# A change to a kernel

A Trainium2 kernel in Tile. Each change is traced through the code before it is run; then its result is given, and at the end why.

## The inputs

From the reference program:

~~~python
D_MODEL = 1024
BATCH = 1
SEQ = 256
DEPTH = 2
N_MIXERS = 4
GROUP_W = D_MODEL // N_MIXERS
HEAD_DIM = 64
N_HEADS = GROUP_W // HEAD_DIM
D_FF = 2816
FFN_RESID = 0.5
SC_WIDTH = 3
CHUNK = 128
CM_WIDTH = 31
RANK_W = 32
RANK_A = 32
RANK_G = 64
A_COLS = 3 * GROUP_W
B_COLS = 2 * GROUP_W
C_COLS = 3 * GROUP_W + RANK_W + RANK_A + RANK_G
D_COLS = 2 * GROUP_W
IN_COLS = A_COLS + B_COLS + C_COLS + D_COLS
RMS_EPS = 1e-6
LN_EPS = 1e-5
GN_EPS = 1e-5 * HEAD_DIM
kernel_name = "hybrid_headgroup_conv_gmlp_rwkv7_conformer"
_first_inputs = setup_inputs
_narrow_inputs = setup_inputs
~~~

The reference program's inputs, by name, type and shape:

~~~text
x: float32 [1, 256, 1024]
ffn1_pre_g: float32 [2, 1024]
ffn1_w_gate: float32 [2, 1024, 2816]
ffn1_w_up: float32 [2, 1024, 2816]
ffn1_w_down: float32 [2, 2816, 1024]
ffn1_post_g: float32 [2, 1024]
mix_pre_g: float32 [2, 1024]
w_in: float32 [2, 1024, 2688]
sc_conv_w: float32 [2, 3, 256]
sg_ln_w: float32 [2, 256]
sg_ln_b: float32 [2, 256]
sg_w: float32 [2, 4, 128, 128]
sg_b: float32 [2, 4, 128]
rk_mu: float32 [2, 896]
rk_w0: float32 [2, 256]
rk_w_up: float32 [2, 32, 256]
rk_a0: float32 [2, 256]
rk_a_up: float32 [2, 32, 256]
rk_g_up: float32 [2, 64, 256]
rk_k_k: float32 [2, 256]
rk_k_a: float32 [2, 256]
rk_r_k: float32 [2, 4, 64]
rk_ln_w: float32 [2, 256]
rk_ln_b: float32 [2, 256]
cm_conv_w: float32 [2, 31, 256]
cm_conv_b: float32 [2, 256]
cm_ln_w: float32 [2, 256]
cm_ln_b: float32 [2, 256]
w_out: float32 [2, 1024, 1024]
mix_post_g: float32 [2, 1024]
ffn2_pre_g: float32 [2, 1024]
ffn2_w_gate: float32 [2, 1024, 2816]
ffn2_w_up: float32 [2, 1024, 2816]
ffn2_w_down: float32 [2, 2816, 1024]
ffn2_post_g: float32 [2, 1024]
~~~

## The kernel

This version passes the check below. Parts that the changes do not touch are left out, as marked.

~~~python
import math
from contextlib import ExitStack
import concourse.bass as bass
import concourse.tile as tile
from concourse import bass_utils, mybir
from concourse.masks import make_identity
from concourse._compat import with_exitstack
F32 = mybir.dt.float32
F32R = mybir.dt.float32r
U8 = mybir.dt.uint8
AF = mybir.ActivationFunctionType
ALU = mybir.AluOpType
P = 128
L = 2
D = 1024
F = 2816
NB = 2
KT = D // P
NG = F // 256
RMS_EPS = 1e-6
LN_EPS = 1e-5
GN_EPS = 64e-5
Q = 0.5 * math.exp(-0.5)
GROUPS = [("rk", 512), ("vl", 384), ("z", 512), ("ca", 512), ("gb", 256), ("uv", 512)]
COLS = {}
# ... lines 26 to 31 left out
NCOLS = _n
C1 = 10
C2 = 4
F1 = 8
F2 = 4
@with_exitstack
def trunk_kernel(ctx: ExitStack, tc: tile.TileContext, a, out):
    nc = tc.nc
    const = ctx.enter_context(tc.tile_pool(name="const", bufs=1))
    wp = ctx.enter_context(tc.tile_pool(name="wp", bufs=14))
    rawp = ctx.enter_context(tc.tile_pool(name="rawp", bufs=4))
    act = ctx.enter_context(tc.tile_pool(name="act", bufs=1))
    work = ctx.enter_context(tc.tile_pool(name="work", bufs=2))
    ps = ctx.enter_context(tc.tile_pool(name="ps", bufs=2, space=bass.MemoryType.PSUM))
    def acc_bank(name):
        return ps.tile([P, 512], F32, name=name, tag="acc", bufs=4)
    def mm_bank(name):
        return ps.tile([P, 512], F32, name=name, tag="mm", bufs=2)
    def tp_bank(name):
        return ps.tile([P, 512], F32, name=name, tag="tp", bufs=2)
    def later(dst, src):
        tc.keep_in_program_order(nc.sync.dma_start(dst, src))
    x = [act.tile([P, D], F32, name=f"x{b}") for b in range(NB)]
    par = const.tile([P, L, NCOLS], F32, name="par")
    g0 = const.tile([P, KT], F32, name="g0")
    xt0 = [[work.tile([P, 4, P], F32, name="xt0", tag="f2", bufs=F2) for h in range(2)] for b in range(NB)]
    def load_xt(b, h):
        later(xt0[b][h], a["xT"][b, h])
    load_xt(0, 0)
    later(g0, a["g0"])
    ident = const.tile([P, P], F32, name="ident")
    make_identity(nc, ident)
    mhalf = const.tile([P, 4], F32, name="mhalf")
    nc.gpsimd.memset(mhalf, -0.5)
    warm = const.tile([P, 1], F32, name="warm")
    nc.scalar.activation(out=warm, in_=mhalf[:, 0:1], func=AF.Silu)
    ones = const.tile([P, P], F32, name="ones")
    nc.vector.memset(ones, 1.0)
    def keep_warm(n):
        bank = mm_bank("warm")
        for _ in range(n):
            tc.keep_in_program_order(nc.tensor.matmul(bank[:, 0:P], lhsT=ones, rhs=ones, start=True, stop=True))
    keep_warm(7)
    masks = const.tile([P, 3, P], U8, name="masks")
    eye = const.tile([P, 8, 16], F32, name="eye")
    upper = const.tile([P, 2], F32, name="upper")
    hind = const.tile([P, 8], F32, name="hind")
    bones = const.tile([P, P], F32, name="bones")
    dpar = const.tile([P, L, 8], F32, name="dpar")
    def late_constants():
        mraw = work.tile([P, 3, P], mybir.dt.int32, name="mraw", tag="c2", bufs=C2)
        later(mraw, a["masks"])
        nc.vector.tensor_copy(masks, mraw)
        later(eye, a["eye"])
        later(upper, a["upper"])
        later(hind, a["hind"])
        later(bones, a["bones"])
        for l in range(L):
            for d0, name, n, f in ((0, "w0", 4, 0.5), (4, "ka", 2, 0.5), (6, "ka", 2, -0.5)):
                c0 = COLS[name][0]
                nc.gpsimd.tensor_scalar(out=dpar[:, l, d0:d0 + n], in0=par[:, l, c0:c0 + n], scalar1=f, scalar2=0.0,
                                        op0=ALU.mult, op1=ALU.add)
    def col(l, name, j=0, n=1):
        c0 = COLS[name][0] + j
        return par[:, l, c0:c0 + n]
    wcount = [0]
    W2 = {0, 1, 2, 4, 9}
    def split(src, shared, pin=False):
        n = src.shape[-1]
        raw = rawp.tile([P, 1024], F32, name="raw", tag="raw")
        nc.sync.dma_start(raw[:, 0:n], src)
        tag = shared
        if shared == "mix":
            tag = "w2" if wcount[0] % 12 in W2 else "w"
            wcount[0] += 1
        nb = 10 if tag == "w2" else 14
        hi = wp.tile([P, 1024], F32R, name="whi", tag=tag, bufs=nb)
        lo = wp.tile([P, 1024], F32R, name="wlo", tag=tag, bufs=nb)
        i0 = nc.scalar.copy(hi[:, 0:n], raw[:, 0:n])
        i1 = nc.vector.tensor_tensor(out=lo[:, 0:n], in0=raw[:, 0:n], in1=hi.bitcast(F32)[:, 0:n], op=ALU.subtract)
        if pin:
            tc.keep_in_program_order(i0)
            tc.keep_in_program_order(i1)
        return hi, lo
    def mm3(dst, sh, sl, hi, lo, c0, n, start, stop):
        nc.tensor.matmul(dst, lhsT=sh, rhs=hi[:, c0:c0 + n], start=start, stop=False)
        nc.tensor.matmul(dst, lhsT=sh, rhs=lo[:, c0:c0 + n], start=False, stop=False)
        nc.tensor.matmul(dst, lhsT=sl, rhs=hi[:, c0:c0 + n], start=False, stop=stop)
    def rsqrt(src, n, mul, eps, name):
        r = work.tile([P, 4], F32, name=name, tag=name, bufs=4)
        nc.gpsimd.tensor_scalar(out=r[:, 0:n], in0=src, scalar1=mul, scalar2=eps, op0=ALU.mult, op1=ALU.add)
        nc.gpsimd.tensor_tensor(out=r[:, 0:n], in0=r[:, 0:n], in1=mhalf[:, 0:n], op=ALU.pow)
        return r
    def rms(ss, eps, name):
        r = work.tile([P, 1], F32, name=name, tag=name, bufs=4)
        nc.gpsimd.tensor_scalar(out=r, in0=ss[:, 0:1], scalar1=ss[:, 1:2], scalar2=eps, op0=ALU.add, op1=ALU.add)
        nc.gpsimd.tensor_tensor(out=r, in0=r, in1=mhalf[:, 0:1], op=ALU.pow)
        return r
    def prenorm_steps(l, b, gname):
        if first_x:
            xh, xl = first_x[b]
        else:
            xh = act.tile([P, KT, P], F32R, name=f"xh{b}")
            xl = act.tile([P, KT, P], F32R, name=f"xl{b}")
        g = col(l, gname, 0, 8)
        xg = {}
        def turn(h, pin=False):
            tp = tp_bank("xT")
            for k in range(4):
                kk = 4 * h + k
                t = nc.tensor.transpose(tp[:, k * P:(k + 1) * P], x[b][:, kk * P:(kk + 1) * P], ident)
                if pin:
                    tc.keep_in_program_order(t)
            xg[h] = work.tile([P, 4, P], F32, name="xg", tag="f2", bufs=F2)
            v = nc.vector.tensor_tensor(out=xg[h], in0=tp.rearrange("p (k t) -> p k t", k=4),
                                    in1=g[:, 4 * h:4 * h + 4].unsqueeze(2).broadcast_to([P, 4, P]), op=ALU.mult)
            if pin:
                tc.keep_in_program_order(v)
        def parts(h):
            sl = slice(4 * h, 4 * h + 4)
            nc.scalar.copy(xh[:, sl, :], xg[h])
            nc.vector.tensor_tensor(out=xl[:, sl, :], in0=xg[h], in1=xh.bitcast(F32)[:, sl, :], op=ALU.subtract)
        def stats():
            sqs = work.tile([P, 512], F32, name="sqs", tag="f2", bufs=F2)
            ss = work.tile([P, 2], F32, name="ss", tag="ss", bufs=4)
            for h in range(2):
                nc.scalar.activation(out=sqs, in_=x[b][:, 512 * h:512 * h + 512], func=AF.Square, scale=1.0 / 32,
                                     accum_out=ss[:, h:h + 1])
            r = rms(ss, RMS_EPS, "rpre")
            return xh, xl, r[:, 0:1]
        return turn, parts, stats
    def prenorm(l, b, gname, pin=False):
        turn, parts, stats = prenorm_steps(l, b, gname)
        for h in range(2):
            turn(h, pin)
            parts(h)
        return stats()
    def postnorm(b, banks, gp, half):
        sqs = work.tile([P, 512], F32, name="sqs", tag="f2", bufs=F2)
        ss = work.tile([P, 2], F32, name="ss", tag="ss", bufs=4)
        pt = [work.tile([P, 512], F32, name="pt", tag="f2", bufs=F2) for h in range(2)]
        for h in range(2):
            nc.scalar.activation(out=sqs, in_=banks[h], func=AF.Square, scale=(2.0 if half else 1.0) / 32,
                                 accum_out=ss[:, h:h + 1])
            nc.vector.tensor_tensor(out=pt[h], in0=banks[h], in1=gp[:, 512 * h:512 * h + 512], op=ALU.mult)
        r = rms(ss, (4.0 if half else 1.0) * RMS_EPS, "rpost")
        for h in range(2):
            hs = slice(512 * h, 512 * h + 512)
            nc.vector.scalar_tensor_tensor(out=x[b][:, hs], in0=pt[h], scalar=r, in1=x[b][:, hs],
                                           op0=ALU.mult, op1=ALU.add)
    def load_gp(idx):
        gp = act.tile([P, D], F32, name="gp")
        later(gp, a["post_g"][idx:idx + 1, :].broadcast_to([P, D]))
        return gp
    def first_parts(b, h):
        if h == 0:
            first_x[b] = [act.tile([P, KT, P], F32R, name=f"{n}{b}") for n in ("xh", "xl")]
        xh, xl = first_x[b]
        for k in range(4):
            kk = 4 * h + k
            tc.keep_in_program_order(
                nc.scalar.activation(out=xh[:, kk, :], in_=xt0[b][h][:, k, :], func=AF.Copy, scale=g0[:, kk:kk + 1]))
            tc.keep_in_program_order(
                nc.vector.scalar_tensor_tensor(out=xl[:, kk, :], in0=xt0[b][h][:, k, :], scalar=g0[:, kk:kk + 1],
                                               in1=xh.bitcast(F32)[:, kk, :], op0=ALU.mult, op1=ALU.subtract))
    first_x = {}
    def ffn(l, f, nxt, first):
        src = a["ffn"][l, f]
        X = nxt["X"]
# ... lines 201 to 203 left out
        def prep_gu(i):
            gu[i] = []
            for u in range(2):
                raw = src[3 * i + u]
                for h in range(2):
                    gu[i].append(split(raw[h], "mix"))
        def prep_dn(i):
            raw = src[3 * i + 2]
            dn[i] = [split(raw[h], "mix") for h in range(2)]
        def begin():
            banks = [mm_bank("pgu") for b in range(NB)]
            raws, parts = [], []
            for q in range(4):
                raws.append(rawp.tile([P, 1024], F32, name="raw", tag="raw"))
# ... lines 218 to 220 left out
                parts.append([wp.tile([P, 1024], F32R, name=n, tag=tag, bufs=nb) for n in ("whi", "wlo")])
            gu[0] = parts
            def half(q, c):
                cs = slice(512 * c, 512 * c + 512)
                hi, lo = parts[q]
                later(raws[q][:, cs], src[q // 2][q % 2][:, cs])
                tc.keep_in_program_order(nc.scalar.copy(hi[:, cs], raws[q][:, cs]))
                tc.keep_in_program_order(
                    nc.vector.tensor_tensor(out=lo[:, cs], in0=raws[q][:, cs], in1=hi.bitcast(F32)[:, cs],
                                            op=ALU.subtract))
            def run(b, k):
                xh, xl = first_x[b]
                hi, lo = parts[k // 2]
                mm3(banks[b], xh[:, k, :], xl[:, k, :], hi, lo, (k % 2) * 512, 512, k == 0, k == KT - 1)
# ... lines 235 to 268 left out
        def GU(b, i):
            xh, xl, r = X[b]
            pg = mm_bank("pgu")
            for k in range(KT):
                hi, lo = gu[i][k // 2]
                mm3(pg, xh[:, k, :], xl[:, k, :], hi, lo, (k % 2) * 512, 512, k == 0, k == KT - 1)
            gate(b, i, pg)
        def gate(b, i, pg):
            r = X[b][2]
            s = work.tile([P, 256], F32, name="silu", tag="f1", bufs=F1)
            nc.scalar.activation(out=s, in_=pg[:, 0:256], func=AF.Silu, scale=r)
            h = work.tile([P, 256], F32, name="h", tag="f1", bufs=F1)
            nc.vector.scalar_tensor_tensor(out=h, in0=pg[:, 256:512], scalar=r, in1=s, op0=ALU.mult, op1=ALU.mult)
            hs[b, i] = h
        def TR(b, i):
            h = hs.pop((b, i))
            tp = tp_bank("hTp")
            for j in range(2):
                nc.tensor.transpose(tp[:, j * P:(j + 1) * P], h[:, j * P:(j + 1) * P], ident)
            hh = work.tile([P, 256], F32R, name="hh", tag="f1", bufs=F1)
            hl = work.tile([P, 256], F32R, name="hl", tag="f1", bufs=F1)
            nc.scalar.copy(hh, tp[:, 0:256])
            nc.vector.tensor_tensor(out=hl, in0=tp[:, 0:256], in1=hh.bitcast(F32), op=ALU.subtract)
            hT[b, i] = (hh, hl)
        def DN(b, i):
            if accs[b] is None:
                accs[b] = [acc_bank(f"dn{b}_{h}") for h in range(2)]
            hh, hl = hT.pop((b, i))
            order = [(j, h) for j in range(2) for h in range(2)]
            if i == NG - 1:
                order = [(j, h) for h in range(2) for j in range(2)]
            for j, h in order:
                hi, lo = dn[i][j]
                js = slice(j * P, (j + 1) * P)
                mm3(accs[b][h], hh[:, js], hl[:, js], hi, lo, 512 * h, 512, i == 0 and j == 0,
                    i == NG - 1 and j == 1)
        def finish(b):
            postnorm(b, accs[b], gp, True)
            nxt["start"](b)
        if first:
            begin()
            TR(0, 0)
            TR(1, 0)
        else:
            prep_gu(0)
            GU(0, 0)
# ... lines 315 to 342 left out
            DN(1, i - 1)
        finish(0)
        DN(1, NG - 1)
        finish(1)
    def mix(l, nxt):
        gp = load_gp(3 * l + 1)
        X = nxt["X"]
        lora = act.tile([P, 768], F32, name="lora")
        later(lora, a["lora"][l])
        sgw = act.tile([P, 4, P], F32, name="sgw")
        later(sgw, a["sgw"][l])
        sgln = act.tile([P, 512], F32, name="sgln")
        later(sgln, a["sgln"][l:l + 1, :].broadcast_to([P, 512]))
        nc.gpsimd.affine_select(out=sgw, in_=sgw, pattern=[[0, 4], [1, P]], compare_op=ALU.is_ge,
                                fill=0.0, base=0, channel_multiplier=-1)
        def zero_tile(shape, name):
            t = wp.tile(shape, F32, name=name, tag="w2", bufs=10)
            nc.gpsimd.memset(t, 0.0)
            return t
        PB = [zero_tile([P, 4, 2, P], f"PB{b}") for b in range(NB)]
        PK = [zero_tile([P, 4, 2, P], f"PK{b}") for b in range(NB)]
        XM = zero_tile([P, NB, 4, P], "XM")
        XT = wp.tile([P, NB, 4, P], F32, name="XT", tag="w2", bufs=10)
        yh = [wp.tile([P, 8, P], F32R, name=f"yh{b}", tag="w2", bufs=10) for b in range(NB)]
        yl = [wp.tile([P, 8, P], F32R, name=f"yl{b}", tag="w2", bufs=10) for b in range(NB)]
        for t in yh + yl:
            nc.gpsimd.memset(t.bitcast(F32)[:, 0, 0:1], 0.0)
        def emit_y(b, m, src, from_psum=False):
            sl = slice(2 * m, 2 * m + 2)
            nc.scalar.copy(yh[b][:, sl, :], src)
            nc.vector.tensor_tensor(out=yl[b][:, sl, :], in0=src, in1=yh[b].bitcast(F32)[:, sl, :], op=ALU.subtract)
        W = {}
        def prep(g, tag="w"):
            n = GROUPS[g][1]
            ps_ = []
            kper = 4 if n > 256 else 8
            for u in range(KT // kper):
                raw = a["win_" + GROUPS[g][0]][l, u]
                for s in range(2):
                    ps_.append(split(raw[s], tag))
            W[g] = (ps_, kper // 2)
        def proj(g, b):
            n = GROUPS[g][1]
            xh, xl, r = X[b]
            pairs, kp = W[g]
            pg = mm_bank("pin")
            for k in range(KT):
                hi, lo = pairs[k // kp]
                mm3(pg[:, 0:n], xh[:, k, :], xl[:, k, :], hi, lo, (k % kp) * n, n, k == 0, k == KT - 1)
            return pg
        def t256(name):
            return work.tile([P, 256], F32, name=name, tag="f1", bufs=F1)
        def c256(name):
            return work.tile([P, 256], F32, name=name, tag="c1", bufs=C1)
        pc = [act.tile([P, 11, P + 1], F32, name=f"pc{b}") for b in range(NB)]
        nc.gpsimd.memset(pc[0][:, 0:7, 0:1], 0.0)
        R = [dict() for _ in range(NB)]
        def c_in(b):
            r = X[b][2]
            for g, n, j0, nj in ((0, 512, 0, 4), (1, 384, 4, 3)):
                pg = proj(g, b)
                ptok = work.tile([P, 512], F32, name="ptok", tag="f2", bufs=F2)
                nc.scalar.activation(out=ptok[:, 0:n], in_=pg[:, 0:n], func=AF.Copy, scale=r)
                tp = tp_bank("pcT")
                for j in range(nj):
                    nc.tensor.transpose(tp[:, j * P:(j + 1) * P], ptok[:, j * P:(j + 1) * P], ident)
                nc.scalar.copy(pc[b][:, j0:j0 + nj, 1:P + 1], tp[:, 0:nj * P].rearrange("p (j t) -> p j t", j=nj))
            if b == 0:
                nc.gpsimd.tensor_copy(pc[1][:, 0:7, 0:1], pc[0][:, 0:7, P:P + 1])
        def c_prep(b):
            S = R[b]
            pcb = pc[b]
            for j0, nj in ((4, 3), (0, 4)):
                diff = work.tile([P, nj, P], F32, name="diff", tag="c2", bufs=C2)
# ... lines 417 to 424 left out
            lt = work.tile([P, P], F32, name="lt", tag="c1", bufs=C1)
            nc.scalar.activation(out=lt[0:32, :], in_=pcb[0:32, 6, 1:P + 1], func=AF.Tanh)
            nc.scalar.copy(lt[32:64, :], pcb[32:64, 6, 1:P + 1])
            nc.scalar.activation(out=lt[64:P, :], in_=pcb[64:P, 6, 1:P + 1], func=AF.Tanh, scale=0.5)
            nc.vector.tensor_scalar(out=lt[64:P, :], in0=lt[64:P, :], scalar1=0.5, scalar2=0.5,
                                    op0=ALU.mult, op1=ALU.add)
            wa = acc_bank("wa")
            gb_ = acc_bank("gx")
            for q in range(6):
                dst = wa[:, q * P:(q + 1) * P] if q < 4 else gb_[:, (q - 4) * P:(q - 3) * P]
                nc.tensor.matmul(dst, lhsT=lora[:, q * P:(q + 1) * P], rhs=lt, start=True, stop=True)
            th = work.tile([P, 4, P], F32, name="th", tag="c2", bufs=C2)
            for j in range(4):
                nc.scalar.activation(out=th[:, j, :], in_=wa[:, j * P:(j + 1) * P], func=AF.Tanh, scale=0.5,
                                     bias=dpar[:, l, j:j + 1])
            c = work.tile([P, 2, P + 1], F32, name="c", tag="c1", bufs=C1)
            nc.gpsimd.memset(c[:, :, 0:1], 0.0)
            for j in range(2):
                nc.vector.tensor_tensor_scan(out=c[:, j, 1:P + 1], data0=th[:, j, :], data1=ones, initial=0.0,
                                             op0=ALU.add, op1=ALU.add)
            cb = work.tile([P, 4], F32, name="cb", tag="cb")
            nc.vector.tensor_scalar(out=cb[:, 0:2], in0=c[:, :, 64], scalar1=Q, scalar2=None, op0=ALU.mult)
            nc.vector.tensor_scalar(out=cb[:, 2:4], in0=c[:, :, 64], scalar1=-Q, scalar2=None, op0=ALU.mult)
            ep = work.tile([P, 2, P + 1], F32, name="ep", tag="c1", bufs=C1)
            em = work.tile([P, 2, P + 1], F32, name="em", tag="c1", bufs=C1)
# ... lines 450 to 453 left out
            edge = work.tile([P, 2], F32, name="edge", tag="edge")
            nc.vector.tensor_copy(edge, ep[:, :, P] if b == 0 else em[:, :, 0])
            S["edge"] = edge
            AT, BT = pcb[:, 7:9, 1:P + 1], pcb[:, 9:11, 1:P + 1]
            kk = work.tile([P, 2, P], F32, name="kk", tag="c1", bufs=C1)
            for j in range(2):
                nc.scalar.activation(out=kk[:, j, :], in_=kT[:, j, :], func=AF.Copy, scale=col(l, "kk", j))
            sq = work.tile([P, 2, P], F32, name="sq", tag="c1", bufs=C1)
# ... lines 462 to 465 left out
            inv = work.tile([P, 4], F32, name="inv", tag="inv")
            nc.vector.tensor_scalar(out=inv, in0=gb_[:, 256:260], scalar1=1e-24, scalar2=None, op0=ALU.max)
            nc.vector.reciprocal(out=inv, in_=inv)
            inv64 = c256("inv64")
            nc.vector.tensor_copy(inv64.rearrange("p (h d) -> p h d", h=4),
                                  inv.unsqueeze(2).broadcast_to([P, 4, 64]))
            invT = acc_bank("invT")
            for j in range(2):
                nc.tensor.transpose(invT[:, j * P:(j + 1) * P], inv64[:, j * P:(j + 1) * P], ident)
            gT = work.tile([P, 2, P], F32, name="gT", tag="c1", bufs=C1)
            nc.scalar.copy(gT, gb_[:, 0:256].rearrange("p (j t) -> p j t", j=2))
            S["gT"] = gT
            nc.vector.scalar_tensor_tensor(out=BT, in0=th[:, 2:4, :], scalar=1.0, in1=kk, op0=ALU.add, op1=ALU.mult)
# ... lines 479 to 484 left out
            k2 = work.tile([P, 2, P], F32, name="k2", tag="c1", bufs=C1)
# ... lines 486 to 489 left out
            rkk = work.tile([P, 2, P], F32, name="rkk", tag="c1", bufs=C1)
# ... lines 491 to 496 left out
            S["AR"] = [pcb[:, j:j + 8:7, 1:P + 1] for j in range(2)]
            tp = acc_bank("vtp")
            for j in range(2):
                nc.tensor.transpose(tp[:, j * P:(j + 1) * P], vT[:, j, :], ident)
            nc.tensor.matmul(tp[:, 256:512], lhsT=bones, rhs=rkk.rearrange("p j t -> p (j t)"),
                             start=True, stop=True)
            vt = c256("vt")
            nc.scalar.copy(vt, tp[:, 0:256])
            S["vt"] = vt
            nc.vector.tensor_tensor(out=vT, in0=tp[:, 256:512].rearrange("p (j t) -> p j t", j=2), in1=vT,
                                    op=ALU.mult)
            if b == 0:
                tb = acc_bank("btp")
                for j in range(2):
                    for i in range(2):
                        q = 2 * j + i
                        nc.tensor.transpose(tb[:, q * P:(q + 1) * P], (BT, kT)[i][:, j, :], ident)
                bt = work.tile([P, 4, P], F32, name="bt", tag="c2", bufs=C2)
                nc.scalar.copy(bt, tb.rearrange("p (q t) -> p q t", q=4))
                S["bt"] = bt
        def hp(h):
            return slice(64 * (h % 2), 64 * (h % 2) + 64)
        mP = masks[:, 0:2, :].unsqueeze(1).broadcast_to([P, 2, 2, P])
        def c_pair(b):
            S = R[b]
            BK, AR = (S["B"], S["K"]), S["AR"]
            for i, dst in ((0, PB[b]), (1, PK[b])):
                pp = [acc_bank("pp0"), acc_bank("pp1")]
                for j in range(2):
                    for e in range(2):
                        nc.tensor.matmul(pp[e][:, j * 256:(j + 1) * 256], lhsT=BK[i][hp(e), j, :],
                                         rhs=AR[j][hp(e)], start=True, stop=True)
                dv = dst.rearrange("p (j e) i t -> p j e i t", e=2)
                for e in range(2):
                    nc.vector.copy_predicated(out=dv[:, :, e], mask=mP,
                                              data=pp[e].rearrange("p (h i t) -> p h i t", h=2, i=2))
        DC = act.tile([P, 8, 32], F32, name="DC")
        def c_diag(b):
            for q in range(4):
                sl = slice(32 * q, 32 * q + 32)
                (nc.gpsimd.tensor_copy if q % 2 else nc.scalar.copy)(DC[sl, 4 * b:4 * b + 4, :], PB[b][sl, :, 1, sl])
        def c_base():
            AS = work.tile([P, 16, 2, 16], F32, name="AS", tag="c2", bufs=C2)
            nc.vector.transpose(AS.rearrange("p t u s -> p (t u s)"),
                                DC.rearrange("p k (u t) -> p t k u", u=2).unsqueeze(4)
                                .broadcast_to([P, 16, 8, 2, 2]))
            A = work.tile([P, 16, 16], F32, name="A16", tag="c1", bufs=C1)
            nc.vector.scalar_tensor_tensor(out=A.rearrange("p s t -> p t s"), in0=AS[:, :, 0, :], scalar=upper[:, 0:1],
                                           in1=AS[:, :, 1, :], op0=ALU.mult, op1=ALU.add)
            xs = work.tile([P, 8, 16], F32, name="xs", tag="c1", bufs=C1)
            nc.gpsimd.tensor_copy(xs, eye)
            for i in range(15):
                m = i // 2 + 1
                n = 15 - i
                t = work.tile([P, 64], F32, name="xt", tag="xt", bufs=2)
                t = t[:, 0:m * n].rearrange("p (m n) -> p m n", m=m)
                mul = nc.vector.tensor_tensor(out=t, in0=xs[:, 0:m, i:i + 1].broadcast_to([P, m, n]),
                                              in1=A[:, i:i + 1, i + 1:16].broadcast_to([P, m, n]), op=ALU.mult)
                if i:
                    tc.keep_in_program_order(mul)
                add = nc.vector.tensor_tensor(out=xs[:, 0:m, i + 1:16], in0=xs[:, 0:m, i + 1:16], in1=t,
                                              op=ALU.add)
                tc.keep_in_program_order(add)
            xw = work.tile([P, 8, 2, 16], F32, name="xw", tag="c1", bufs=C1)
            for u in range(2):
                tc.keep_in_program_order(
                    nc.vector.tensor_scalar(out=xw[:, :, u, :], in0=xs, scalar1=upper[:, u:u + 1], scalar2=None,
                                            op0=ALU.mult))
            for q in range(4):
                sl = slice(32 * q, 32 * q + 32)
                o = XM[sl, :, :, sl].rearrange("p b h (u m c) -> p m (b h) u c", u=2, m=8)
                end = nc.vector.transpose(o, xw[sl].rearrange("p m u r -> p (m u r)"))
                tc.keep_in_program_order(end)
            for b in range(NB):
                R[b]["Xm"], R[b]["XT"] = XM[:, b], XT[:, b]
                tx(b)
            return end
        def tx(b):
            S = R[b]
            tp = acc_bank("xtp")
            for h in range(4):
                nc.tensor.transpose(tp[:, h * P:(h + 1) * P], S["Xm"][:, h, :], ident)
            nc.scalar.copy(S["XT"], tp.rearrange("p (h t) -> p h t", h=4))
        def c_z(b):
            S = R[b]
            zp = acc_bank("zp")
            for h in range(4):
                nc.tensor.matmul(zp[:, h * P:(h + 1) * P], lhsT=PB[b][:, h, 1, :], rhs=S["Xm"][:, h, :],
                                 start=True, stop=True)
            z = work.tile([P, 4, P], F32, name="zz", tag="c2", bufs=C2)
            nc.scalar.copy(z, zp.rearrange("p (h t) -> p h t", h=4))
            S["z"] = z
        def c_w(b, i):
            S = R[b]
            w = acc_bank("wps")
            last = i == 6
            for h in range(4):
                if last:
                    nc.tensor.matmul(w[:, h * P:(h + 1) * P], lhsT=S["z"][:, h, :], rhs=S["XT"][:, h, :],
                                     start=True, stop=True)
                else:
                    nc.tensor.matmul(w[:, h * P:(h + 1) * P], lhsT=S["XT"][:, h, :], rhs=S["z"][:, h, :],
                                     start=True, stop=True)
            wv = w.rearrange("p (h t) -> p h t", h=4)
            if last:
                nc.scalar.copy(S["XT"][0:64, :, 64:P], wv[0:64, :, 64:P])
                return
            if i == 4:
                nc.vector.copy_predicated(out=S["Xm"], mask=masks[:, 2:3, :].broadcast_to([P, 4, P]), data=wv)
            else:
                for q in (32, 96):
                    nc.scalar.copy(S["Xm"][q:q + 32, :, q - 32:q], wv[q:q + 32, :, q - 32:q])
            tx(b)
        def own(bank):
            return bank.rearrange("p (j a d) -> p j a d", j=2, a=4)[:, :, 0::3, :]
        def c_level(i):
            for b in range(NB):
                c_z(b)
            for b in range(NB):
                c_w(b, i)
        def c_u(b, S0):
            S = R[b]
            vt = S["vt"]
            xp = acc_bank("x0")
            for h in range(4):
                j = h // 2
                reg = xp[:, h * P:(h + 1) * P]
                nc.tensor.matmul(reg, lhsT=PK[b][:, h, 1, :], rhs=vt[:, j * P:(j + 1) * P], start=True,
                                 stop=S0 is None)
                if S0 is not None:
                    nc.tensor.matmul(reg, lhsT=S["A"][:, j, :], rhs=S0[:, j, :], start=False, stop=True)
            x0 = c256("x0s")
            nc.scalar.copy(x0.rearrange("p (j e d) -> p j e d", j=2, e=2), own(xp))
            up = acc_bank("u")
            for h in range(4):
                j = h // 2
                nc.tensor.matmul(up[:, h * P:(h + 1) * P], lhsT=S["XT"][:, h, :], rhs=x0[:, j * P:(j + 1) * P],
                                 start=True, stop=True)
            u = c256("us")
            nc.scalar.copy(u.rearrange("p (j e d) -> p j e d", j=2, e=2), own(up))
            S["u"] = u
        def c_state():
            S = R[0]
            sp = acc_bank("sp")
            step = work.tile([P, 2], F32, name="step", tag="edge2")
            nc.vector.tensor_tensor(out=step, in0=S["edge"], in1=R[1]["edge"], op=ALU.mult)
            for j in range(2):
                js = slice(j * P, (j + 1) * P)
                nc.tensor.matmul(sp[:, js], lhsT=S["bt"][:, 2 * j, :], rhs=S["u"][:, js], start=True, stop=False)
                nc.tensor.matmul(sp[:, js], lhsT=S["bt"][:, 2 * j + 1, :], rhs=S["vt"][:, js], start=False, stop=True)
            S0 = work.tile([P, 2, P], F32, name="S0", tag="c1", bufs=C1)
            nc.gpsimd.memset(S0, 0.0)
            for h in range(4):
                j, cs = h // 2, slice(64 * (h % 2), 64 * (h % 2) + 64)
                nc.scalar.activation(out=S0[hp(h), j, cs], in_=sp[hp(h), j * P + cs.start:j * P + cs.stop],
                                     func=AF.Copy, scale=step[hp(h), j:j + 1])
            return S0
        def c_y(b, S0):
            S = R[b]
            vt = S["vt"]
            yp = acc_bank("yp")
            for h in range(4):
                j = h // 2
                js = slice(j * P, (j + 1) * P)
                reg = yp[:, h * P:(h + 1) * P]
                nc.tensor.matmul(reg, lhsT=PK[b][:, h, 0, :], rhs=vt[:, js], start=True, stop=False)
                if S0 is not None:
                    nc.tensor.matmul(reg, lhsT=S["R"][:, j, :], rhs=S0[:, j, :], start=False, stop=False)
                nc.tensor.matmul(reg, lhsT=PB[b][:, h, 0, :], rhs=S["u"][:, js], start=False, stop=True)
            st = work.tile([P, 4, 6], F32, name="st", tag="st")
            mv = work.tile([P, 4, 2], F32, name="mv", tag="mv")
            def reg64(h):
                c0 = h * P + 64 * (h % 2)
                return yp[:, c0:c0 + 64]
            for h in range(4):
                nc.vector.bn_stats(out=st[:, h, :], in_=reg64(h))
            for h in range(4):
                nc.vector.bn_aggr(out=mv[:, h, :], in_=st[:, h, :])
            rs = rsqrt(mv[:, :, 1], 4, 1.0, GN_EPS, "rgn")
            yn = c256("yn")
            for h in range(4):
                nc.vector.tensor_scalar(out=yn[:, 64 * h:64 * h + 64], in0=reg64(h), scalar1=mv[:, h, 0:1],
                                        scalar2=rs[:, h:h + 1], op0=ALU.subtract, op1=ALU.mult)
            S["yn"] = yn
        def c_out(b):
            S = R[b]
            yn = S["yn"]
            tp = acc_bank("ynT")
            for j in range(2):
                nc.tensor.transpose(tp[:, j * P:(j + 1) * P], yn[:, j * P:(j + 1) * P], ident)
            o = work.tile([P, 2, P], F32, name="oc", tag="c1", bufs=C1)
            for j in range(2):
# ... lines 689 to 693 left out
        zT = act.tile([P, 2, 256 + 30], F32, name="zT")
        nc.gpsimd.memset(zT[:, :, 0:30], 0.0)
        ca_T = act.tile([P, 2, 256 + 2], F32, name="caT")
        nc.gpsimd.memset(ca_T[:, :, 0:2], 0.0)
        def ln_stats(src, eps, name):
            st = work.tile([P, 6], F32, name="st1", tag="st1")
            mv = work.tile([P, 2], F32, name=name + "mv", tag=name + "mv")
            nc.vector.bn_stats(out=st, in_=src)
            nc.vector.bn_aggr(out=mv, in_=st)
            return mv, rsqrt(mv[:, 1:2], 1, 1.0, eps, name)
        def d_in(b):
            pg = proj(2, b)
            r = X[b][2]
            rh = work.tile([P, 1], F32, name="rh", tag="rh")
            nc.gpsimd.tensor_scalar(out=rh, in0=r, scalar1=0.5, scalar2=0.0, op0=ALU.mult, op1=ALU.add)
            tz = t256("tk")
            nc.scalar.activation(out=tz, in_=pg[:, 256:512], func=AF.Tanh, scale=rh)
# ... lines 711 to 714 left out
            for j in range(2):
                nc.tensor.transpose(tp[:, j * P:(j + 1) * P], z[:, j * P:(j + 1) * P], ident)
            nc.scalar.copy(zT[:, :, 30 + P * b:30 + P * b + P], tp[:, 0:256].rearrange("p (j t) -> p j t", j=2))
        zc = act.tile([P, 2, 256], F32, name="zc")
        def d_conv(k0, k1):
            for k in range(k0, k1):
                for j in range(2):
                    w = col(l, "cm", 31 * j + k)
                    if k == 0:
                        nc.scalar.activation(out=zc[:, j, :], in_=zT[:, j, 0:256], func=AF.Identity, scale=w,
                                             bias=col(l, "cmb", j))
                    else:
                        nc.vector.scalar_tensor_tensor(out=zc[:, j, :], in0=zT[:, j, k:k + 256], scalar=w,
                                                       in1=zc[:, j, :], op0=ALU.mult, op1=ALU.add)
        def d_out(b):
# ... lines 730 to 739 left out
            yd = work.tile([P, 2, P], F32, name="yd", tag="f1", bufs=F1)
# ... lines 741 to 744 left out
        def a_in(b):
            r = X[b][2]
            pg = proj(3, b)
            gc = t256("tk")
            nc.scalar.activation(out=gc, in_=pg[:, 0:256], func=AF.Copy, scale=r)
            ca = t256("tk")
            nc.vector.scalar_tensor_tensor(out=ca, in0=pg[:, 256:512], scalar=r, in1=gc, op0=ALU.mult, op1=ALU.mult)
            tp = tp_bank("caTp")
            for j in range(2):
                nc.tensor.transpose(tp[:, j * P:(j + 1) * P], ca[:, j * P:(j + 1) * P], ident)
            nc.scalar.copy(ca_T[:, :, 2 + P * b:2 + P * b + P], tp[:, 0:256].rearrange("p (j t) -> p j t", j=2))
        def a_out(b):
# ... lines 757 to 763 left out
            o = work.tile([P, 2, P], F32, name="ao", tag="f1", bufs=F1)
# ... lines 765 to 774 left out
        def b_in(b):
            r = X[b][2]
            pg = proj(5, b)
            uv = work.tile([P, 512], F32, name="uvt", tag="f2", bufs=F2)
# ... lines 779 to 787 left out
            for h in range(4):
                j = h // 2
                nc.tensor.matmul(sp[:, h * P:(h + 1) * P], lhsT=sgw[:, h, :], rhs=vn[:, j * P:(j + 1) * P],
                                 start=True, stop=True)
            yb = t256("tk")
            for h in range(4):
                c0 = h * P + 64 * (h % 2)
                hs = slice(64 * h, 64 * h + 64)
                nc.vector.scalar_tensor_tensor(out=yb[:, hs], in0=sp[:, c0:c0 + 64], scalar=col(l, "sgb", h),
                                               in1=uv[:, hs], op0=ALU.add, op1=ALU.mult)
            tp = tp_bank("ybT")
            for j in range(2):
                nc.tensor.transpose(tp[:, j * P:(j + 1) * P], yb[:, j * P:(j + 1) * P], ident)
            emit_y(b, 1, tp[:, 0:256].rearrange("p (j t) -> p j t", j=2))
        wo = []
        def prep_out(u, tag="w"):
            raw = a["wout"][l, u]
            wo.extend([split(raw[h], tag) for h in range(2)])
        def wout(b, banks, ks, first, last):
            for n, k in enumerate(ks):
                hi, lo = wo[k]
                for h in range(2):
                    mm3(banks[h], yh[b][:, KORD[k], :], yl[b][:, KORD[k], :], hi, lo, 512 * h, 512,
                        first and n == 0, last and n == len(ks) - 1)
        prep(2)
        prep(0)
# ... lines 814 to 833 left out
        with tc.issue_after(end.ins):
# ... lines 835 to 850 left out
            prep_out(2)
            prep_out(3, "w2")
            c_out(0)
            d_out(1)
        for b in range(NB):
            banks = [mm_bank("wo"), mm_bank("wo")] if b == 0 else [acc_bank("wo"), acc_bank("wo")]
            wout(b, banks, range(0, 6), True, False)
            wout(b, banks, range(6, 8), False, True)
            postnorm(b, banks, gp, False)
            nxt["start"](b)
# ... lines 861 to 864 left out
    def first_stats(b):
        made = prenorm_steps(0, b, "g1")[2]()
        if b:
            first_x.clear()
        return made
    for n, (kind, l, f, _) in enumerate(phases):
        nx = {"X": [None, None]}
        if n + 1 < len(phases):
            nl, ng = phases[n + 1][1], phases[n + 1][3]
            def start(b, nl=nl, ng=ng, nx=nx):
                nx["X"][b] = prenorm(nl, b, ng)
        else:
            def start(b):
                for h in range(2):
                    hs = slice(512 * h, 512 * h + 512)
                    (nc.sync, nc.scalar)[h].dma_start(out[b * P:(b + 1) * P, hs], x[b][:, hs])
        step = {"X": cur["X"], "start": start}
        if kind == "ffn":
            ffn(l, f, step, first_stats if n == 0 else None)
        else:
            mix(l, step)
        cur = nx
KORD = [0, 1, 2, 3, 6, 7, 4, 5]
def _masks():
    import numpy as np
    p = np.arange(P)[:, None]
    q = np.arange(P)[None, :]
    m = np.zeros((P, 3, P), np.int32)
    m[:, 0] = p <= q
    m[:, 1] = p < q
    m[:, 2] = (p % 32 >= 16) & (q // 16 == p // 16 - 1)
    return m
def _pack(inp):
    import numpy as np
    g = {k: np.asarray(v) for k, v in inp.items()}
    o = {"x": g["x"].reshape(256, D)}
    o["xT"] = o["x"].reshape(2, P, 2, 4, P).transpose(0, 2, 4, 3, 1)
    o["g0"] = g["ffn1_pre_g"][0].reshape(KT, P).T
    def halves(w):
        w = w.reshape(w.shape[:-1] + (2, w.shape[-1] // 2))
        return np.ascontiguousarray(np.swapaxes(w, -2, -3))
    ffn = np.empty((L, 2, 3 * NG, P, 2048), np.float32)
    for f in (0, 1):
        n = f"ffn{f + 1}_"
        for l in range(L):
            gate = g[n + "w_gate"][l].reshape(2, 4, P, NG, 256)
            up = g[n + "w_up"][l].reshape(2, 4, P, NG, 256)
            gu = np.concatenate([gate, up], axis=-1).transpose(3, 0, 2, 1, 4).reshape(NG, 2, P, 2048)
            dn = g[n + "w_down"][l].reshape(NG, 2, P, D).transpose(0, 2, 1, 3).reshape(NG, P, 2048)
            v = ffn[l, f].reshape(NG, 3, P, 2048)
            v[:, 0:2] = gu
            v[:, 2] = dn
# ... lines 917 to 919 left out
    for name, n in GROUPS:
        c = g["w_in"][:, :, start[name]:start[name] + n]
        kper = 4 if n > 256 else 8
        c = c.reshape(L, KT // kper, kper, P, n).transpose(0, 1, 3, 2, 4)
        o["win_" + name] = halves(c.reshape(L, KT // kper, P, kper * n))
# ... lines 925 to 927 left out
    def put(name, arr):
        c0, c1 = COLS[name]
        par[:, :, c0:c1] = arr
    def chan(v):
        return v.reshape(L, -1, P).transpose(2, 0, 1)
    put("g1", chan(g["ffn1_pre_g"]))
    put("gm", chan(g["mix_pre_g"]))
# ... lines 935 to 957 left out
    o["post_g"] = np.stack([g["ffn1_post_g"], g["mix_post_g"], g["ffn2_post_g"]], axis=1).reshape(3 * L, D)
    o["masks"] = _masks()
    m, r = np.arange(8)[:, None], np.arange(16)[None, :]
    o["eye"] = np.stack([r == 2 * m + p % 2 for p in range(P)]).astype(np.float32)
# ... lines 962 to 971 left out
    o["bones"] = bones
    return o
def kernel(**inputs):
    import numpy as np
# ... lines 976 to 979 left out
    for name, v in _pack(inputs).items():
        v = np.ascontiguousarray(v)
        arrays["in_" + name] = v
        aps[name] = nc.dram_tensor("in_" + name, v.shape, mybir.dt.from_np(v.dtype), kind="ExternalInput").ap()
    out = nc.dram_tensor("out", (256, D), F32, kind="ExternalOutput").ap()
    with tile.TileContext(nc) as tc:
        trunk_kernel(tc, aps, out)
    r = run_bass_kernel_spmd(nc, [arrays], core_ids=[0])
    return r.results[0]["out"].reshape(1, 256, D)
~~~

## The check

Each version is built for the chip and then run in the instruction-level simulator with its race detector on. The run must end, and the outputs must be finite and agree with the reference within bounds. A version can fail by a data race, a semaphore race, a deadlock, NaN or inf, wrong values, a read of memory that it has not written, or a refusal by the build. The simulator fills memory that was never written with NaN and refuses most reads of bytes that still belong to an earlier tile. Tile gives a tile its slot at its first write; tiles of one tag take their slots in the order in which the code first writes them, while other ready work may be reordered; a deadlock over slots is found when the kernel is built.

## Change 1, to the kernel above

~~~diff
--- before.py
+++ after.py
@@ -72,7 +72,8 @@
         for _ in range(n):
             tc.keep_in_program_order(nc.tensor.matmul(bank[:, 0:P], lhsT=ones, rhs=ones, start=True, stop=True))
     keep_warm(7)
-    masks = const.tile([P, 3, P], U8, name="masks")
+    masks = const.tile([P, 2, P], U8, name="masks")
+    near = const.tile([P, 64], U8, name="near")
     eye = const.tile([P, 8, 16], F32, name="eye")
     upper = const.tile([P, 2], F32, name="upper")
     hind = const.tile([P, 8], F32, name="hind")
@@ -81,7 +82,8 @@
     def late_constants():
         mraw = work.tile([P, 3, P], mybir.dt.int32, name="mraw", tag="c2", bufs=C2)
         later(mraw, a["masks"])
-        nc.vector.tensor_copy(masks, mraw)
+        nc.vector.tensor_copy(masks, mraw[:, 0:2])
+        nc.vector.tensor_copy(near, mraw[:, 2, 0:64])
         later(eye, a["eye"])
         later(upper, a["upper"])
         later(hind, a["hind"])
@@ -361,8 +363,9 @@
             return t
         PB = [zero_tile([P, 4, 2, P], f"PB{b}") for b in range(NB)]
         PK = [zero_tile([P, 4, 2, P], f"PK{b}") for b in range(NB)]
-        XM = zero_tile([P, NB, 4, P], "XM")
-        XT = wp.tile([P, NB, 4, P], F32, name="XT", tag="w2", bufs=10)
+        XM = work.tile([P, NB, 4, 64], F32, name="XM", tag="XM", bufs=1)
+        nc.gpsimd.memset(XM, 0.0)
+        XT = zero_tile([P, NB, 4, P], "XT")
         yh = [wp.tile([P, 8, P], F32R, name=f"yh{b}", tag="w2", bufs=10) for b in range(NB)]
         yl = [wp.tile([P, 8, P], F32R, name=f"yl{b}", tag="w2", bufs=10) for b in range(NB)]
         for t in yh + yl:
@@ -564,54 +567,79 @@
                                             op0=ALU.mult))
             for q in range(4):
                 sl = slice(32 * q, 32 * q + 32)
-                o = XM[sl, :, :, sl].rearrange("p b h (u m c) -> p m (b h) u c", u=2, m=8)
+                o = XM[sl, :, :, 32 * (q % 2):32 * (q % 2) + 32].rearrange("p b h (u m c) -> p m (b h) u c", u=2, m=8)
                 end = nc.vector.transpose(o, xw[sl].rearrange("p m u r -> p (m u r)"))
                 tc.keep_in_program_order(end)
             for b in range(NB):
                 R[b]["Xm"], R[b]["XT"] = XM[:, b], XT[:, b]
                 tx(b)
             return end
+        def half(e):
+            return slice(64 * e, 64 * e + 64)
         def tx(b):
             S = R[b]
             tp = acc_bank("xtp")
-            for h in range(4):
-                nc.tensor.transpose(tp[:, h * P:(h + 1) * P], S["Xm"][:, h, :], ident)
-            nc.scalar.copy(S["XT"], tp.rearrange("p (h t) -> p h t", h=4))
-        def c_z(b):
+            for g in range(2):
+                nc.tensor.transpose(tp[:, g * P:(g + 1) * P],
+                                    S["Xm"][:, 2 * g:2 * g + 2, :].rearrange("p h c -> p (h c)"), ident)
+            t = c256("xt2")
+            nc.scalar.copy(t, tp[:, 0:256])
+            S["X2"] = t.rearrange("p (g e c) -> p g e c", g=2, e=2)
+        def tx_last(b):
+            S = R[b]
+            tp = acc_bank("xtp")
+            for h in range(4):
+                for e in range(2):
+                    nc.tensor.matmul(tp[half(e), 64 * h:64 * h + 64], lhsT=S["Xm"][half(e), h, :],
+                                     rhs=ident[half(e), half(e)], start=True, stop=True)
+            for e in range(2):
+                nc.scalar.copy(S["XT"][half(e), :, half(e)], tp[half(e), 0:256].rearrange("p (h c) -> p h c", h=4))
+        def c_z(b, i):
             S = R[b]
             zp = acc_bank("zp")
-            for h in range(4):
-                nc.tensor.matmul(zp[:, h * P:(h + 1) * P], lhsT=PB[b][:, h, 1, :], rhs=S["Xm"][:, h, :],
-                                 start=True, stop=True)
-            z = work.tile([P, 4, P], F32, name="zz", tag="c2", bufs=C2)
-            nc.scalar.copy(z, zp.rearrange("p (h t) -> p h t", h=4))
-            S["z"] = z
+            if i == 6:
+                for h in range(4):
+                    nc.tensor.matmul(zp[64:P, 64 * h:64 * h + 64], lhsT=PB[b][0:64, h, 1, 64:P],
+                                     rhs=S["Xm"][0:64, h, :], start=True, stop=True)
+                z = c256("zz")
+                nc.scalar.copy(z[64:P, :], zp[64:P, 0:256])
+                S["z"] = z
+                return
+            for h in range(4):
+                for e in range(2):
+                    c0 = P * (h // 2) + 64 * e
+                    nc.tensor.matmul(zp[half(h % 2), c0:c0 + 64], lhsT=PB[b][half(e), h, 1, half(e)],
+                                     rhs=S["Xm"][half(e), h, :], start=True, stop=True)
+            z = c256("zz")
+            nc.scalar.copy(z, zp[:, 0:256])
+            S["z"] = z.rearrange("p (g e c) -> p g e c", g=2, e=2)
         def c_w(b, i):
             S = R[b]
             w = acc_bank("wps")
-            last = i == 6
-            for h in range(4):
-                if last:
-                    nc.tensor.matmul(w[:, h * P:(h + 1) * P], lhsT=S["z"][:, h, :], rhs=S["XT"][:, h, :],
-                                     start=True, stop=True)
-                else:
-                    nc.tensor.matmul(w[:, h * P:(h + 1) * P], lhsT=S["XT"][:, h, :], rhs=S["z"][:, h, :],
-                                     start=True, stop=True)
-            wv = w.rearrange("p (h t) -> p h t", h=4)
-            if last:
-                nc.scalar.copy(S["XT"][0:64, :, 64:P], wv[0:64, :, 64:P])
+            if i == 6:
+                for h in range(4):
+                    nc.tensor.matmul(w[0:64, 64 * h:64 * h + 64], lhsT=S["z"][64:P, 64 * h:64 * h + 64],
+                                     rhs=S["XT"][64:P, h, 64:P], start=True, stop=True)
+                nc.scalar.copy(S["XT"][0:64, :, 64:P], w[0:64, 0:256].rearrange("p (h t) -> p h t", h=4))
                 return
+            for h in range(4):
+                for e in range(2):
+                    hh = half(h % 2)
+                    nc.tensor.matmul(w[half(e), 64 * h:64 * h + 64], lhsT=S["X2"][hh, h // 2, e, :],
+                                     rhs=S["z"][hh, h // 2, e, :], start=True, stop=True)
+            wv = w[:, 0:256].rearrange("p (h t) -> p h t", h=4)
             if i == 4:
-                nc.vector.copy_predicated(out=S["Xm"], mask=masks[:, 2:3, :].broadcast_to([P, 4, P]), data=wv)
+                nc.vector.copy_predicated(out=S["Xm"], mask=near.unsqueeze(1).broadcast_to([P, 4, 64]), data=wv)
+                tx(b)
             else:
                 for q in (32, 96):
-                    nc.scalar.copy(S["Xm"][q:q + 32, :, q - 32:q], wv[q:q + 32, :, q - 32:q])
-            tx(b)
+                    nc.scalar.copy(S["Xm"][q:q + 32, :, 0:32], wv[q:q + 32, :, 0:32])
+                tx_last(b)
         def own(bank):
             return bank.rearrange("p (j a d) -> p j a d", j=2, a=4)[:, :, 0::3, :]
         def c_level(i):
             for b in range(NB):
-                c_z(b)
+                c_z(b, i)
             for b in range(NB):
                 c_w(b, i)
         def c_u(b, S0):
@@ -892,7 +920,7 @@
     m = np.zeros((P, 3, P), np.int32)
     m[:, 0] = p <= q
     m[:, 1] = p < q
-    m[:, 2] = (p % 32 >= 16) & (q // 16 == p // 16 - 1)
+    m[:, 2] = (p % 32 >= 16) & (q < 64) & (q // 16 == p % 64 // 16 - 1)
     return m
 def _pack(inp):
     import numpy as np
~~~

### Trace

1. The hunks, in order.
- `masks` shrinks to [P,2,P]; new `near` [P,64] U8.
- `late_constants` fills both from `mraw`.
- `XM` moves to `work`, [P,NB,4,64], own tag; `XT` becomes a `zero_tile` on "w2".
- `c_base`: diagonal blocks go to columns `32*(q%2)`.
- `tx` makes two transposes into an "acc" bank and copies to a "c1" tile `X2`. New `tx_last`: eight 64x64 matmuls into one "acc" bank. `c_z(b, i)` and `c_w` use 64x64 matmuls; `z` moves from "c2" to "c1".
- `c_level` passes `i`.
- `_masks` plane 2 becomes compact.

2. Masks. `mP` reads `masks[:, 0:2, :]`, still complete. The only printed reader of plane 2 now reads `near`, written by `tensor_copy(near, mraw[:, 2, 0:64])`. For p=16: 16%64//16-1=0, columns 0..15. For p=112: 48//16-1=2, columns 32..47; the old value was q//16=6, columns 96..111, which is 32..47 within the upper half. The two agree.

3. Slots. "w2" has 10 slots. Before: PB 2, PK 2, XM, XT, yh 2, yl 2 = 10. After: 9, with XT now written by its memset before yh and yl. `prep_out(3, "w2")` gains a free slot. XM adds 2·4·64·4 = 2048 bytes per partition; the total cannot be formed from the printed lines. The calls of `c_level` are left out (lines 814 to 850); `c_w` distinguishes i=4, i=6 and one other level, called 5 here.

4. "c1" pressure, 10 slots. During the levels, long-lived tiles are `gT` and `vt` per block, 4 in all, plus whatever the omitted lines of `c_prep` keep. New live tiles: X2(0), X2(1), z(0), z(1), which makes 8. At level 4, `tx(0)` writes a new X2 after `c_w(0,4)` has read the old X2(0) and z(0), so their slots come free without waiting on later work. Does `xw` hold a slot? Its last readers are the four DVE transposes ahead of `tx`. No cycle shows in the printed lines.

5. XM layout. q=0: rows 0..31, columns 0..31. q=1: rows 32..63, columns 32..63. q=2: rows 64..95, columns 0..31. q=3: rows 96..127, columns 32..63. Row p, column c holds X[p, 64·(p//64)+c]. `memset(XM, 0.0)` covers the rest.

6. `tx`. The input is [128, (h c)=128], contiguous since 2·64 columns are adjacent. The output has partition 64·(h%2)+c and column p, so `X2[half(h%2), h//2, e, :]` is the transpose of X's diagonal block e. All 256 copied columns are written. Both transposes use the full array.

7. Values at levels 4 and 5. `c_z` writes `zp[half(h % 2), c0:c0 + 64]` = PB_ee^T·X_ee, with c0 = 0, 64 for h=0,1 and 128, 192 for h=2,3. Both partition halves by 256 columns are covered. `c_w` computes X2^T·z = X_ee·Z_ee into `w[half(e), 64h:64h+64]`; lhsT and rhs both start at `hh`. Level 5 copies rows 32..63 and 96..127, columns 0..31, matching old columns 0..31 and 64..95. X and the wanted blocks lie inside the 64-blocks, so the cross terms dropped are zero in those blocks.

8. Level 6. Old Z[64:128, 0:64] = PB[0:64, 64:128]^T·X_00, since X[64:,0:64] is zero; the new matmul computes exactly that into `zp[64:P, ...]`. Old w[0:64, 64:128] = sum over k in 64..127 of z[k,m]·XT[k,n], as XT[0:64,64:128] is still zero; the new lines match. Only `z[64:P]` is written and read. `tx_last` fills XT's diagonal blocks, the memset supplies XT[64:128, 0:64], and `c_u` reads a fully written XT. Every matmul has `start=True, stop=True`, so cleared written-bits lose no partial sum. Arithmetic and coverage hold.

9. PSUM writes by row tile. The Trainium skill, "TensorE: Matmul & The Clock Gate", says the row tile comes from the start partition of lhsT and rhs, and that matmuls in distinct row groups run concurrently; starts and ends are in order, which does not stop overlap. The Trainium skill, "PSUM — Partial Sum Buffer", says different row tiles may not access one bank at the same time, software must order them, and two such writes into one bank and quadrant raised the collision error. Tile serialises same-bank pairs across two engines but gives two TensorE instructions queue order only, which does not cover different row tiles.

10. `c_z`, i=4, by hand, all into the single bank `zp`:
- h=0, e=0: row tile 0, output partitions 0..63, columns 0..63.
- h=0, e=1: row tile 64, output partitions 0..63, columns 64..127.
- h=1, e=0 and e=1: row tiles 0 and 64, partitions 64..127.
- h=3, e=1, the last: row tile 64, partitions 64..127, columns 192..255, directly after row tile 0 on the same partitions.

Is the first pair ordered? As two TensorE instructions they get queue order only, disjoint columns or not, and no other instruction stands between them in the loop. They share bank and quadrants 0 and 1 from different row tiles. Compare `c_pair`: `pp = [acc_bank("pp0"), acc_bank("pp1")]` gives each row tile `hp(e)` its own bank; `c_z` has one `acc_bank("zp")`. The suspicion runs through to a bank conflict.

11. `c_w`, i=4. h=0, e=1: row tile 0, partitions 64..127. h=1, e=0: row tile 64, partitions 0..63. h=1, e=1: row tile 64, partitions 64..127. Row tiles 0 and 64 write the same quadrants of `w` two instructions apart, with nothing ordering completion. The same fault, met later.

12. `tx_last`. e=0 is row tile 0 onto partitions 0..63, e=1 is row tile 64 onto 64..127: one bank, different quadrants. It breaks the per-bank wording but not the per-quadrant one, and comes after steps 10 and 11. Level 6 uses one row tile per bank: 0 in `c_z`, 64 in `c_w`. Clean.

13. Legality. Start partitions are 0 or 64, lhsT and rhs match, outputs are fp32 within one bank. GpSimd touches only SBUF; the `copy_predicated` has one PSUM input, and `near` and `Xm` both start at partition 0.

14. Weighing. Values, coverage and masks hold. Space and "c1" slots cannot be fully summed and show no fault in the printed lines. The unordered row-tile writes into `zp` are present on every schedule and are met at the first `c_z(0, 4)`, ahead of those in `c_w` and `tx_last`. The forecast is a PSUM bank conflict between `zp[0:64, 0:64]` from row tile 0 and `zp[0:64, 64:128]` from row tile 64.

Verdict before the run: it fails with a data race (chance of passing: 14 in 100).

### Result

The version failed with a data race.

~~~text
PsumBankConflict: PSUM bank conflict (core 0): PE WRITE(zp_2485) and the earlier PE WRITE(zp_2485) both use PSUM bank 4, partitions 0-31, and nothing orders them: the earlier instruction is PE instruction #1230 and engine PE is only synchronized with PE instructions through #1199. PSUM collision: two Tensor Engine matmuls from different row tiles (stationary operands at SBUF partitions 0 and 64, tiling mode 64x64) write the same PSUM bank quadrant (partitions 0-63 and 0-63) without ordering. The PE array runs different row tiles of one tiling mode concurrently; on trn2 this is NRT error 1004 (PSUM_COLLISION) at 4 or more fp32 columns per matmul and silently wrong sums at 1-2 columns.
Prior Instruction I-2486 :  PE Matmult out=[dt.float32@zp_2485_set:[[512, 64], [1, 64]]] in=[dt.float32@XM_1746_set:[[512, 64], [1, 64]], dt.float32@PB0_1738_set+128:[[1024, 64], [1, 64]]] start_tensor_calc=True stop_tensor_calc=True tile_size=(64, 64) tile_position=(0, 0) 
Current Instruction I-2487 :  PE Matmult out=[dt.float32@zp_2485_set+64:[[512, 64], [1, 64]]] in=[dt.float32@XM_1746_set+32768:[[512, 64], [1, 64]], dt.float32@PB0_1738_set+65728:[[1024, 64], [1, 64]]] start_tensor_calc=True stop_tensor_calc=True tile_size=(64, 64) tile_position=(64, 0) 
~~~

## Trying a fix

Step 10 found this: instructions I-2486 and I-2487 are its h=0 pair, `zp_2485` at +0 and +64, from partitions 0 and 64 into partitions 0-63 of bank 4. Steps 11 and 12 name the other sites. The patch gives each row tile its own bank.

~~~diff
--- before.py
+++ after.py
@@ -588,15 +588,16 @@
         def tx_last(b):
             S = R[b]
-            tp = acc_bank("xtp")
+            tps = [acc_bank("xtp0"), acc_bank("xtp1")]
             for h in range(4):
                 for e in range(2):
-                    nc.tensor.matmul(tp[half(e), 64 * h:64 * h + 64], lhsT=S["Xm"][half(e), h, :],
+                    nc.tensor.matmul(tps[e][half(e), 64 * h:64 * h + 64], lhsT=S["Xm"][half(e), h, :],
                                      rhs=ident[half(e), half(e)], start=True, stop=True)
             for e in range(2):
-                nc.scalar.copy(S["XT"][half(e), :, half(e)], tp[half(e), 0:256].rearrange("p (h c) -> p h c", h=4))
+                nc.scalar.copy(S["XT"][half(e), :, half(e)],
+                               tps[e][half(e), 0:256].rearrange("p (h c) -> p h c", h=4))
         def c_z(b, i):
             S = R[b]
-            zp = acc_bank("zp")
             if i == 6:
+                zp = acc_bank("zp")
                 for h in range(4):
                     nc.tensor.matmul(zp[64:P, 64 * h:64 * h + 64], lhsT=PB[b][0:64, h, 1, 64:P],
@@ -606,16 +607,18 @@
                 S["z"] = z
                 return
+            zps = [acc_bank("zp0"), acc_bank("zp1")]
             for h in range(4):
                 for e in range(2):
-                    c0 = P * (h // 2) + 64 * e
-                    nc.tensor.matmul(zp[half(h % 2), c0:c0 + 64], lhsT=PB[b][half(e), h, 1, half(e)],
+                    c0 = 64 * (h // 2)
+                    nc.tensor.matmul(zps[e][half(h % 2), c0:c0 + 64], lhsT=PB[b][half(e), h, 1, half(e)],
                                      rhs=S["Xm"][half(e), h, :], start=True, stop=True)
             z = c256("zz")
-            nc.scalar.copy(z, zp[:, 0:256])
             S["z"] = z.rearrange("p (g e c) -> p g e c", g=2, e=2)
+            for e in range(2):
+                nc.scalar.copy(S["z"][:, :, e, :], zps[e][:, 0:128].rearrange("p (g c) -> p g c", g=2))
         def c_w(b, i):
             S = R[b]
-            w = acc_bank("wps")
             if i == 6:
+                w = acc_bank("wps")
                 for h in range(4):
                     nc.tensor.matmul(w[0:64, 64 * h:64 * h + 64], lhsT=S["z"][64:P, 64 * h:64 * h + 64],
@@ -623,16 +626,22 @@
                 nc.scalar.copy(S["XT"][0:64, :, 64:P], w[0:64, 0:256].rearrange("p (h t) -> p h t", h=4))
                 return
+            ws = [acc_bank("wps0"), acc_bank("wps1")]
             for h in range(4):
                 for e in range(2):
                     hh = half(h % 2)
-                    nc.tensor.matmul(w[half(e), 64 * h:64 * h + 64], lhsT=S["X2"][hh, h // 2, e, :],
+                    c0 = 64 * (h // 2)
+                    nc.tensor.matmul(ws[h % 2][half(e), c0:c0 + 64], lhsT=S["X2"][hh, h // 2, e, :],
                                      rhs=S["z"][hh, h // 2, e, :], start=True, stop=True)
-            wv = w[:, 0:256].rearrange("p (h t) -> p h t", h=4)
+            for s in range(2):
+                wv = ws[s][:, 0:128].rearrange("p (g t) -> p g t", g=2)
+                if i == 4:
+                    nc.vector.copy_predicated(out=S["Xm"][:, s::2, :],
+                                              mask=near.unsqueeze(1).broadcast_to([P, 2, 64]), data=wv)
+                else:
+                    for q in (32, 96):
+                        nc.scalar.copy(S["Xm"][q:q + 32, s::2, 0:32], wv[q:q + 32, :, 0:32])
             if i == 4:
-                nc.vector.copy_predicated(out=S["Xm"], mask=near.unsqueeze(1).broadcast_to([P, 4, 64]), data=wv)
                 tx(b)
             else:
-                for q in (32, 96):
-                    nc.scalar.copy(S["Xm"][q:q + 32, :, 0:32], wv[q:q + 32, :, 0:32])
                 tx_last(b)
         def own(bank):
~~~

Each bank of `c_z`, `c_w` and `tx_last` now takes one row tile, and a slot is reused only after its reader. The pairs fit the four "acc" slots, since each is copied out before a later pair needs it; no new tile enters "c1". Columns 0..127 of each bank are fully written where whole partitions are read. Remaining risks are the two-head stepped views in `copy_predicated` and slot order in the left-out callers, and both look small. Chance of passing: 86 in 100.

The patched version passed the check.

The pass confirms that one bank per row tile in `c_z`, `c_w` and `tx_last` clears the reported conflict, and that masks, values and "acc" slots hold; it was not run on a chip. The patch cures the fault and keeps the compact layout. It gives up one-bank evacuation: `c_z` and `c_w` make more copies at the levels before 6, and there, as in `tx_last`, each call takes two "acc" slots. The `tx_last` hunk was not tested alone, and the reported same-quadrant rule does not require it. The slot forecast leaned on left-out callers.

## Why change 1 failed

The deciding rule is in the Trainium skill, "PSUM — Partial Sum Buffer": row tiles of one tiling mode run concurrently, so unordered writes from two of them into one bank and quadrant collide, on disjoint columns too. That page measured error 1004 at 4 or more fp32 columns and these matmuls write 64, so a chip would be harmed too. Before the change, `c_z`, `c_w` and `tx` used full-array operations, which have only one row tile.

The trace in hindsight. Step 10 decided it, on the rule in step 9.

Steps 3 and 14 rested on the left-out `c_level` calls, with "called 5 here" and "the first `c_z(0, 4)`" as guesses; the message confirms `PB0` and h=0 but not `i`. Step 4 rested on left-out `c_prep` lines. The builds settle space and slots: no refusal, no "c1" deadlock. The patched version keeps the masks, the `XM` layout, `tx` and the level 6 matmuls, which supports steps 2, 5, 6 and 8. It does not settle step 12: the failing run stopped before `tx_last`, and the patched version gives its row tiles separate banks. Step 11 was not shown by a run alone either, since its lines were mended together with those of step 10.

To carry over. When a change splits full-array matmuls into smaller tiles, list for all matmuls that nothing orders, adjacent or not, the start partition of `lhsT`, the PSUM bank and the output quadrants. Two row tiles of one tiling mode writing one bank and quadrant with no ordering collide even on disjoint columns.
